# A change to a kernel

A Trainium2 kernel in Tile for eight cores. Each change is traced through the code before it is run; then its result is given, and at the end why.

## The inputs

From the reference program:

~~~python
D_MODEL = 1024
BATCH = 1
SEQ = 1024
DEPTH = 1
HEAD_DIM = 64
DILATIONS = (1, 4, 16)
KEYS_PER_QUERY = 128
WINDOWS = tuple(KEYS_PER_QUERY * d for d in DILATIONS)
N_GROUPS = len(DILATIONS)
HEADS_PER_GROUP = 4
ATT_HEADS = N_GROUPS * HEADS_PER_GROUP
ATT_WIDTH = ATT_HEADS * HEAD_DIM
ATT_OUT_WIDTH = HEADS_PER_GROUP * HEAD_DIM
QUERY_BLOCK = 64
N_BUCKETS = 32
MAX_DISTANCE = WINDOWS[-1]
RWKV_HEADS = D_MODEL // HEAD_DIM
RWKV_WIDTH = RWKV_HEADS * HEAD_DIM
DECAY_LORA = 64
ICLR_LORA = 64
GATE_LORA = 128
RWKV_COLS = 3 * RWKV_WIDTH + DECAY_LORA + ICLR_LORA + GATE_LORA
N_BRANCHES = 2
IN_COLS = 3 * ATT_WIDTH + RWKV_COLS + N_BRANCHES * D_MODEL
D_FF = 4 * D_MODEL
NORM_EPS = 1e-6
LN_X_EPS = 64e-5
L2_EPS = 1e-12
kernel_name = "hybrid_dilated_attn_rwkv7_gated_block"
_drawn_inputs = setup_float32
def setup_float32(seed: int = 0) -> dict:
    key = jax.random.key(0)
    ks = jax.random.split(key, 32)
    L = DEPTH
    nrm = lambda k, shape, scale: jax.random.normal(k, shape, jnp.float32) * scale
    gain = lambda k, shape: 1.0 + 0.05 * jax.random.normal(k, shape, jnp.float32)
    return {
        "x": nrm(ks[0], (BATCH, SEQ, D_MODEL), 1.0),
        "rel_bias": nrm(ks[1], (N_BUCKETS, ATT_HEADS), 0.2),
        "norm_mix_pre": gain(ks[2], (L, D_MODEL)),
        "norm_mix_post": gain(ks[3], (L, D_MODEL)),
        "norm_ffn_pre": gain(ks[4], (L, D_MODEL)),
        "norm_ffn_post": gain(ks[5], (L, D_MODEL)),
        "w_in": nrm(ks[6], (L, D_MODEL, IN_COLS), D_MODEL ** -0.5),
        "b_gate": nrm(ks[7], (L, N_BRANCHES * D_MODEL), 0.02),
        "shift_mu": jax.random.uniform(ks[8], (L, RWKV_COLS), jnp.float32),
        "w0": jax.random.uniform(ks[9], (L, RWKV_WIDTH), jnp.float32, -6.0, 1.0),
        "w_w2": nrm(ks[10], (L, DECAY_LORA, RWKV_WIDTH), 0.1 * DECAY_LORA ** -0.5),
        "a0": nrm(ks[11], (L, RWKV_WIDTH), 0.1),
        "w_a2": nrm(ks[12], (L, ICLR_LORA, RWKV_WIDTH), 0.5 * ICLR_LORA ** -0.5),
        "w_g2": nrm(ks[13], (L, GATE_LORA, RWKV_WIDTH), GATE_LORA ** -0.5),
        "k_k": 0.85 + 0.05 * jax.random.normal(ks[14], (L, RWKV_WIDTH), jnp.float32),
        "k_a": gain(ks[15], (L, RWKV_WIDTH)),
        "r_k": nrm(ks[16], (L, RWKV_HEADS, HEAD_DIM), 0.1),
        "ln_x_w": gain(ks[17], (L, RWKV_WIDTH)),
        "ln_x_b": nrm(ks[18], (L, RWKV_WIDTH), 0.02),
        "w_att_branch": nrm(ks[19], (L, ATT_OUT_WIDTH, D_MODEL), ATT_OUT_WIDTH ** -0.5),
        "w_rwkv_branch": nrm(ks[20], (L, RWKV_WIDTH, D_MODEL), RWKV_WIDTH ** -0.5),
        "w_out": nrm(ks[21], (L, D_MODEL, D_MODEL), D_MODEL ** -0.5),
        "w_ffn1": nrm(ks[22], (L, D_MODEL, D_FF), D_MODEL ** -0.5),
        "w_ffn2": nrm(ks[23], (L, D_FF, D_MODEL), D_FF ** -0.5),
    }
def setup_float32(seed=0):
    import zlib
    import numpy as np
    out = dict(_drawn_inputs(seed))
    spreads = {}
    factors = {'b_gate': 8.0, 'w_w2': 8.0, 'ln_x_b': 4.038}
    for name, (base, spread) in spreads.items():
        noise = np.random.default_rng([zlib.crc32(name.encode()), seed]).standard_normal(out[name].shape)
        drawn = base * np.exp(spread * noise) if base else spread * noise
        out[name] = __import__('jax').numpy.asarray(drawn.astype(out[name].dtype))
    for name, factor in factors.items():
        out[name] = (out[name] * factor).astype(out[name].dtype)
    return out
def setup_inputs():
    return {k: jnp.asarray(v).astype(jnp.bfloat16) for k, v in setup_float32(0).items()}
~~~

## The kernel

This version passes the check below. Parts that the changes do not touch are left out, as marked.

~~~python
import math
import ml_dtypes
import numpy as np
import concourse.bass as bass
from concourse import mybir
BF = mybir.dt.bfloat16
F32 = mybir.dt.float32
ACTF = mybir.ActivationFunctionType
ALU = mybir.AluOpType
AX = mybir.AxisListType
GROUPS = [list(range(8))]
C8 = ("core_a", "core_b", "hbm")
NEG = -1.0e30
DILS = (1, 4, 16)
STARTS = [0, 1, 2, 3, 4, 5, 6, 7, 8, 9, 10, 11, 12, 13, 14, 15, 16, 22, 30, 40, 54, 73, 99,
          134, 182, 246, 332, 450, 609, 825, 1117, 1513]
LVEC = (1280, 384, 384)
def input_shard_spec():
    return {
        "w0": (None, C8),
        "a0": (None, C8),
        "w_w2": (None, None, C8),
# ... lines 23 to 35 left out
    def lvl(b):
        return (((r // (2 * b)) == (c // (2 * b))) & ((r // b) % 2 == 0) & ((c // b) % 2 == 1)).astype(np.float32)
    def lvl_t(b):
        return (((r // (2 * b)) == (c // (2 * b))) & ((r // b) % 2 == 1) & ((c // b) % 2 == 0)).astype(np.float32)
    same = (i[:, None] // 64) == (i[None, :] // 64)
# ... lines 41 to 74 left out
def kernel(tc, ins, outs):
    nc = tc.nc
    pe, act, dve, pool, sp = nc.tensor, nc.scalar, nc.vector, nc.gpsimd, nc.sync
    PS = bass.MemoryType.PSUM
# ... lines 79 to 83 left out
    bias_dram = nc.dram_tensor("bias_vecs", [1, sum(LVEC)], BF)
    from contextlib import ExitStack
    with ExitStack() as ctx:
        cp = ctx.enter_context(tc.tile_pool(name="const", bufs=1))
        wp = ctx.enter_context(tc.tile_pool(name="wbig", bufs=4, side="right"))
        psa = ctx.enter_context(tc.tile_pool(name="psa", bufs=2, space=PS))
        psb = ctx.enter_context(tc.tile_pool(name="psb", bufs=3, space=PS))
        psc = ctx.enter_context(tc.tile_pool(name="psc", bufs=1, space=PS))
        def A():
            return psa.tile([128, 1024], F32, name="pa", tag="pa")
        def B(dt=F32):
            return psb.tile([128, 512] if dt is F32 else [128, 1024], dt, name="pb", tag="pb")
        p2 = ctx.enter_context(ExitStack())
        pp = p2.enter_context(tc.tile_pool(name="rw", bufs=1))
        p1 = ctx.enter_context(ExitStack())
        rp = p1.enter_context(tc.tile_pool(name="prep", bufs=1, side="right"))
        xp = p2.enter_context(tc.tile_pool(name="proj", bufs=1))
        p0 = ExitStack()
        x0 = p0.enter_context(tc.tile_pool(name="xload", bufs=1))
        def coll(*pairs):
            outs_ = [p[0] for p in pairs]
            with tc.collective(replica_groups=GROUPS, shared_outs=outs_, sems=1) as cc:
                (rsem,) = cc.sems
                inc = 0
                for o, i, kw in pairs:
                    inc += cc.remote_dma_broadcast_einops(o, i, remote_sem=rsem, **kw)
                cc.wait_inc(rsem, inc, acquire=outs_)
        warm = cp.tile([128, 128], BF, name="warm")
        pool.memset(warm[:], 0.0)
        mhalf = cp.tile([128, 16], F32, name="mhalf")
        pool.memset(mhalf[:], -0.5)
        pw = cp.tile([128, 1], F32, name="pw")
        pool.memset(pw[:], 1.0)
        pool.tensor_tensor(pw[:], pw[:], mhalf[:, 0:1], ALU.pow)
        wps = psb.tile([128, 512], F32, name="pb", tag="pb")
        for _ in range(40):
            pe.matmul(wps[:, 0:128], warm[:], warm[:], start=True, stop=True)
        lnb10 = cp.tile([128, 1], F32, name="lnb10")
        pool.memset(lnb10[:], 10.0 * math.log(2.0))
        rstm = rp.tile([128, 512], BF, name="rstm")
        pool.memset(rstm[:], 1.0)
        pool.memset(rstm[:].rearrange("p (c t) -> p c t", t=64)[:, :, 0:1], 0.0)
        EL = rp.tile([128, 16, 66], BF, name="EL")
        pool.memset(EL[:, :, 0:1], 1.0)
        NCC = 4 * 128 + 11 * 64 + 8
        cst = cp.tile([128, NCC], BF, name="cst")
        sp.dma_start(out=cst[:, 0:128], in_=c_const[:, 0:128])
        prow1 = cp.tile([8, 128], BF, name="prow1")
        pool.dma_start(out=prow1[:], in_=ins["norm_mix_pre"][0, :].rearrange("(a b) -> a b", a=8))
        xt = [x0.tile([128, 1024], BF, name=f"x{n}") for n in range(8)]
# ... lines 134 to 137 left out
        GC = R0 + 3328
        prow = cp.tile([28, 128], BF, name="prow")
# ... lines 140 to 150 left out
        wl = xp.tile([128, 8, 256], BF, name="wl")
        sp.dma_start(out=wl[:], in_=w_in[0, :, R0 + 3072:R0 + 3328].rearrange("(k p) c -> p k c", p=128))
        sp.dma_start(out=cst[:, 128:], in_=c_const[:, 128:])
        wr = xp.tile([128, 3, 8, 128], BF, name="wr")
        for j in (1, 0, 2):
            sp.dma_start(out=wr[:, j], in_=w_in[0, :, bass.ds(pid * 128 + R0 + j * 1024, 128)].rearrange("(k p) c -> p k c", p=128))
        relb = cp.tile([33, 3], BF, name="relb")
# ... lines 158 to 160 left out
        oh = [x0.tile([33, 1024], BF, name="oh0", tag="oh", bufs=1), x0.tile([33, 1024], BF, name="oh1", tag="oh1", bufs=1)]
# ... lines 162 to 165 left out
        def K(i):
            return cst[:, 512 + i * 64:512 + (i + 1) * 64]
# ... lines 168 to 172 left out
        wlo2 = cp.tile([128, 128], BF, name="wlo2")
        sp.dma_start(out=wlo2[0:64, :], in_=ins["w_w2"][0, :, :])
        sp.dma_start(out=wlo2[64:128, :], in_=ins["w_a2"][0, :, :])
        wg2 = cp.tile([128, 128], BF, name="wg2")
        sp.dma_start(out=wg2[:], in_=ins["w_g2"][0, :, :])
        wg = xp.tile([128, 8, 256], BF, name="wg")
        sp.dma_start(out=wg[:], in_=w_in[0, :, bass.ds(pid * 256 + GC, 256)].rearrange("(k p) c -> p k c", p=128))
        AORD = [(0, 0), (0, 1), (0, 2), (1, 1), (1, 2), (1, 0), (2, 1), (2, 2), (2, 0)]
        wa = xp.tile([128, 8, 576], BF, name="wa")
# ... lines 182 to 184 left out
        lnwb = cp.tile([128, 2, 128], BF, name="lnwb")
# ... lines 186 to 188 left out
        def wtile(pl, src, kk):
            t = pl.tile([128, kk, 4096 // kk], BF, name="wb", tag="wb")
            sp.dma_start(out=t[:], in_=src.rearrange("(k p) c -> p k c", p=128))
            return t
# ... lines 193 to 197 left out
        def wload(pl, n):
            for _ in range(n):
                wts.append(wtile(pl, *wsrc[len(wts)]))
        ssq = cp.tile([128, 9], F32, name="ssq")
        rst = cp.tile([128, 9], F32, name="rst")
        def rsq(dst, src, n, eps):
            pool.tensor_scalar(dst, src, 1.0 / 1024, eps, ALU.mult, ALU.add)
            pool.tensor_tensor(dst, dst, mhalf[:, 0:n], ALU.pow)
        hT = xp.tile([128, 8, 1024], BF, name="hT")
        diag = x0.tile([128, 8, 128], BF, name="diag")
        lnw_ = cp.tile([128, 1], F32, name="lnwarm")
# ... lines 209 to 211 left out
        gmix = cp.tile([128, 8], F32, name="gmix")
        dve.tensor_copy(gmix[:], pt1[:, 0:8])
        for _ in range(44):
# ... lines 215 to 225 left out
        def evac_scaled(i, out, in_, scale_ap):
            if i % 2 == 0:
                act.activation(out, in_, ACTF.Copy, scale=scale_ap)
            else:
                dve.tensor_scalar(out, in_, scale_ap, None, ALU.mult)
# ... lines 231 to 240 left out
        par_t = cp.tile([128, 28], F32, name="par_t")
        dve.tensor_copy(par_t[:], pt[:, 0:28])
        omu = cp.tile([128, 5], F32, name="omu")
        dve.tensor_scalar(omu[:], par_t[:, 0:5], -1.0, 1.0, ALU.mult, ALU.add)
        hb = cp.tile([128, 2], F32, name="hb")
        dve.tensor_scalar(hb[:], par_t[:, 5:7], 0.5, None, ALU.mult)
        hbg = cp.tile([128, 2], F32, name="hbg")
        dve.tensor_scalar(hbg[:], par_t[:, 26:28], 0.5, None, ALU.mult)
        kac = cp.tile([128, 2], F32, name="kac")
# ... lines 250 to 252 left out
        hrk = cp.tile([128, 2], BF, name="hrk")
        dve.tensor_scalar(hrk[:], hind, par_t[:, 9:10], None, ALU.mult)
        HT = [slice(0, 512), slice(512, 1024)]
        def shift(src, mi, out, hf):
            o = out if out.shape[1] == 512 else out[:, HT[hf]]
            f1 = rp.tile([128, 512], BF, name="f1", tag="f1", bufs=3)
            act.activation(f1[:], src[hf], ACTF.Copy, scale=omu[:, mi:mi + 1])
            dve.scalar_tensor_tensor(o[:, 1:512], src[hf][:, 0:511], par_t[:, mi:mi + 1], f1[:, 1:512], ALU.mult, ALU.add)
            if hf == 0:
                pool.tensor_copy(o[:, 0:1], f1[:, 0:1])
            else:
                dve.scalar_tensor_tensor(o[:, 0:1], src[0][:, 511:512], par_t[:, mi:mi + 1], f1[:, 0:1], ALU.mult, ALU.add)
        def proj(w):
            ts = [A()[:, 0:512], B()[:]]
            for nf in range(2):
                for k in range(8):
                    pe.matmul(ts[nf], w[:, k], hT[:, k, HT[nf]], start=(k == 0), stop=(k == 7))
            return ts
        def T2(name):
            return rp.tile([128, 1024], BF, name=name)
        def tmp(name, dt=BF):
            return rp.tile([128, 512] if dt is BF else [128, 1024], dt, name=name, tag="tmp" if dt is BF else "tmpf", bufs=11 if dt is BF else 3)
        kx, vx = T2("kx"), T2("vx")
        hs = range(2)
        AR = pp.tile([128, 8, 2, 128], BF, name="AR")
        EmL, ta, btl, ktl, rk, sg = T2("EmL"), T2("ta"), T2("btl"), T2("ktl"), T2("rk"), T2("sg")
        eLC = pp.tile([128, 16], F32, name="eLC")
# ... lines 280 to 290 left out
        for hf in hs:
            ss = psc.tile([128, 512], F32, name="pc", tag="pc")
# ... lines 293 to 301 left out
        for i, parts in enumerate((((0, 0, 512), (0, 512, 512)), ((0, 0, 256), (1, 256, 256), (1, 512, 128), (2, 640, 384)))):
            bvec = x0.tile([1, 1024], BF, name="bvec", tag="bvec", bufs=2)
            for nf in range(2):
                ps = psc.tile([128, 512], F32, name="pc", tag="pc")
# ... lines 306 to 328 left out
        for hf in hs:
# ... lines 330 to 339 left out
            def ar(i):
                return AR[:, bs, i, :].rearrange("p b (c t) -> p b c t", t=64)
            def b3(ap):
                return ap.rearrange("p (b c t) -> p b c t", c=2, t=64)
            def el(off):
                return EL[:].rearrange("p (b c) t -> p b c t", c=2)[:, bs, :, off:off + 64]
# ... lines 346 to 354 left out
        v1 = rp.tile([128, 1024], BF, name="v1")
# ... lines 356 to 358 left out
        lsend = rp.tile([128, 128], BF, name="lsend")
        p0.close()
        p3 = p2.enter_context(tc.tile_pool(name="units", bufs=1))
        bt12 = {}
        def bt0_load(r, a):
            t = pp.tile([128, 640], BF, name="bt0", tag="bt0", bufs=4)
            n0 = 512 + 128 * a
            sp.dma_start(out=t[:, 0:n0], in_=bass.AP(bias_dram, 131 - 128 * a - 2 * r, [[4, 128], [1, n0]]))
            return t
        for a in range(2):
            n1 = 128 + 128 * a
            t = pp.tile([128, 2, n1], BF, name=f"bt12_{a}")
# ... lines 371 to 375 left out
        def hown(k):
            return hT[:, k, :].rearrange("p (i r q) -> p r i q", r=2, q=2)[:, :, :, bass.ds(par, 1)]
        def attn_proj(c0, m, scale, name):
            ps = A()
            for k in range(8):
                pe.matmul(ps[0:m, 0:512].rearrange("p (r i) -> p r i", r=2), wa[:, k, c0:c0 + m], hown(k)[:, :, :, 0], start=(k == 0), stop=(k == 7))
            ts = []
            for i, sc in enumerate(scale):
                t = pp.tile([64, 512], BF, name=f"{name}{i}")
                act.activation(t[:], ps[64 * i:64 * i + 64, 0:512], ACTF.Copy, scale=sc)
                ts.append(t)
            return ts
        q0, q1 = attn_proj(0, 128, (0.125, 0.125), "t1")
        q2, k1 = attn_proj(128, 128, (0.125, 1.0), "t2")
        def U(name):
            return p3.tile([128, 16, 64], BF, name=name, tag="u", bufs=14)
        def K4(name, shape, dt=BF):
            return p3.tile(shape, dt, name=name, tag="k4", bufs=4)
        H = [slice(0, 64), slice(64, 128)]
        def m2(mask2, n):
            return mask2.rearrange("p (a c) -> p a c", a=1).broadcast_to([128, n, mask2.shape[1]])
        def uv(t, h):
            return t[:].rearrange("p (b h) c -> p b h c", h=2)[:, :, h, :]
        def v3(ap, n):
            return ap.rearrange("p (b c) -> p b c", b=n)
        btl_b = lambda b: btl[:, b * 128:(b + 1) * 128]
        ktl_b = lambda b: ktl[:, b * 128:(b + 1) * 128]
        QB = [range(0, 4), range(4, 8)]
        QS = [slice(0, 4), slice(4, 8)]
        QU = [slice(0, 8), slice(8, 16)]
        Nm, T_, TT_, RB = U("Nm"), U("T_"), U("TT_"), U("RB")
        Bt = K4("Bt", [128, 16, 128])
        KR = K4("KR", [128, 16, 2, 64])
        vt, be, ke = U("vt"), U("be"), U("ke")
        flq = lambda tl, q: tl[:, QU[q], :].rearrange("p b c -> p (b c)")
        for q in range(2):
# ... lines 412 to 418 left out
            psn = [B(), psc.tile([128, 512], F32, name="pc", tag="pc")]
# ... lines 420 to 430 left out
        def premask(lv):
            t = U("NL")
            for q in range(2):
                (dve if lv == 2 else pool).tensor_tensor(t[:, QU[q]], Nm[:, QU[q]], m2(m_lvl[lv], 8), ALU.mult)
            return t
        NLn = premask(2)
        ps = B()
# ... lines 438 to 440 left out
        lrec = rp.tile([128, 8, 128], BF, name="lrec")
        AG = dict(repeat="R p f -> S p R f")
        coll((lrec[:], lsend[:], AG))
        lr1 = [lrec[:, 0:4].rearrange("p r f -> p (r f)"), lrec[:, 4:8].rearrange("p r f -> p (r f)")]
        v12 = pp.tile([128, 4, 128], BF, name="v12")
        v0 = pp.tile([128, 8, 64], BF, name="v0")
        k0 = pp.tile([64, 1024], BF, name="k0")
        k2_ = pp.tile([64, 512], BF, name="k2_")
        def vproj():
            ps = A()
            for nf in range(2):
                for k in range(8):
                    pe.matmul(ps[:, HT[nf]], wa[:, k, 256:384], hT[:, k, HT[nf]], start=(k == 0), stop=(k == 7))
            act.activation(k0[:], ps[64:128, :], ACTF.Copy)
            act.activation(k2_[:].rearrange("p (r i) -> p r i", r=2), ps[0:64, :].rearrange("p (i r q) -> p r i q", r=2, q=2)[:, :, :, bass.ds(par, 1)][:, :, :, 0], ACTF.Copy)
            yield
            ps = A()
            for r in range(2):
                for a in range(2):
                    for k in range(8):
                        j = r * 2 + a
                        pe.matmul(ps[:, j * 128:(j + 1) * 128], hown(k)[:, r, a * 128:(a + 1) * 128, 0], wa[:, k, 384:512], start=(k == 0), stop=(k == 7))
            act.activation(v12[:].rearrange("p a b -> p (a b)"), ps[:, 0:512], ACTF.Copy)
            yield
            for n in range(8):
                for k in range(8):
                    pe.matmul(ps[:, 512 + n * 64:512 + (n + 1) * 64], hT[:, k, n * 128:(n + 1) * 128], wa[:, k, 512:576], start=(k == 0), stop=(k == 7))
            act.activation(v0[:].rearrange("p a b -> p (a b)"), ps[:, 512:1024], ACTF.Copy)
            yield
        oT = pp.tile([64, 8, 2, 32], BF, name="oT")
        def att_tile(r, a):
# ... lines 472 to 493 left out
            mx = pp.tile([128, 4], F32, name="mx", tag="mx", bufs=2)
            P = pp.tile([128, 1152], BF, name="P", tag="P", bufs=1)
            sm = pp.tile([128, 4], F32, name="sm", tag="sm", bufs=2)
# ... lines 497 to 511 left out
            PT = pp.tile([128, 9, 128], BF, name="PT", tag="PT", bufs=1)
            pt_ = psa.tile([128, 2048], BF, name="pt", tag="pa")
# ... lines 514 to 532 left out
        gsend = pp.tile([128, 8, 2, 128], BF, name="gsend")
        def gate(j):
            ps = A()
            for nf in range(2):
                for k in range(8):
                    pe.matmul(ps[:, HT[nf]], wg[:, k, j * 128:(j + 1) * 128], hT[:, k, HT[nf]], start=(k == 0), stop=(k == 7))
                    if k == 7:
                        act.activation(gsend[:, nf * 4:nf * 4 + 4, j, :], ps[:, HT[nf]].rearrange("p (s f) -> p s f", s=4), ACTF.Tanh, scale=0.5, bias=hbg[:, j:j + 1])
                    yield
        for hf in hs:
            lo = 1 - hf
            pool.tensor_tensor(v1[:, hf * 512 + lo:hf * 512 + 512], v1[:, hf * 512 + lo:hf * 512 + 512], vraw[:, hf * 512 + lo - 1:hf * 512 + 511], ALU.add)
        def side_work(q):
            psn = [B(), B()]
            for b in QB[q]:
                for h in range(2):
                    for c in range(2):
                        pe.matmul(psn[h][H[c], (b % 4) * 128:(b % 4 + 1) * 128], ktl_b(b)[H[h], H[c]], AR[H[h], b, :, H[c]], start=True, stop=True, skip_group_check=True)
            for h in range(2):
                act.activation(KR[:].rearrange("p (b h) a c -> p b h (a c)", h=2)[:, QS[q], h, :], v3(psn[h][:], 4), ACTF.Copy)
            pool.tensor_tensor(KR[:, QU[q], 0, :], KR[:, QU[q], 0, :], m2(m_upneg, 8), ALU.mult)
            pool.tensor_tensor(KR[:, QU[q], 1, :], KR[:, QU[q], 1, :], m2(m_upinc, 8), ALU.mult)
            pool.tensor_tensor(RB[:, QU[q]], RB[:, QU[q]], m2(m_upinc, 8), ALU.mult)
            yield
            for src, dst in ((lambda b: vx[:, b * 128:(b + 1) * 128], vt), (lambda b: AR[:, b, 0, :], None), (btl_b, be), (ktl_b, ke)):
                ps = B(BF)
                for j, b in enumerate(QB[q]):
                    pe.transpose(ps[:, j * 128:(j + 1) * 128], src(b), ident)
                if dst is None:
                    act.activation(Bt[:, QU[q], 0:64], ps[:, 0:512].rearrange("p (u i) -> p u i", i=64), ACTF.Copy, scale=-1.0)
                else:
                    act.activation(flq(dst, q), ps[:, 0:512], ACTF.Copy)
                yield
            ps = B()
            for j in range(8):
                u = q * 8 + j
                for c in range(2):
                    pe.matmul(ps[H[c], j * 64:(j + 1) * 64], KR[H[c], u, 0, :], vt[H[c], u, :], start=True, stop=True, skip_group_check=True)
            act.activation(Bt[:, QU[q], 64:128], v3(ps[:], 8), ACTF.Copy)
            yield
        def both(*gens):
            gens = list(gens)
            while gens:
                for g in list(gens):
                    try:
                        next(g)
                        yield
                    except StopIteration:
                        gens.remove(g)
        def serial(*gens):
            for g in gens:
                yield from g
        def fill(g, n=1):
            for _ in range(n):
                next(g, None)
        back = both(serial(side_work(0), side_work(1)), serial(vproj(), att_tile(0, 0), att_tile(1, 0), att_tile(0, 1)))
        last = att_tile(1, 1)
        gates = serial(gate(0), gate(1))
        for lv in (2, 4, 8, 16, 32):
            NL = NLn
            NLn = premask(2 * lv) if lv < 32 else None
            G = U("G")
            Tn = U("Tn") if lv < 32 else None
            TTn = U("TTn")
            for q in range(2):
                ps = B()
                for j in range(8):
                    u = q * 8 + j
                    for c in range(2):
                        pe.matmul(ps[H[c], j * 64:(j + 1) * 64], NL[H[c], u, :], TT_[H[c], u, :], start=True, stop=True, skip_group_check=True)
                act.activation(flq(G, q), ps[:], ACTF.Copy)
            fill(back, 2)
            for q in range(2):
                ps = B()
                for j in range(8):
                    u = q * 8 + j
                    for c in range(2):
                        pe.matmul(ps[H[c], j * 64:(j + 1) * 64], T_[H[c], u, :], G[H[c], u, :], start=True, stop=True, skip_group_check=True)
                dve.tensor_tensor(flq(TTn, q), ps[:], flq(TT_, q), ALU.add)
                if Tn is not None:
# ... lines 613 to 624 left out
            T_, TT_ = Tn, TTn
            if lv == 16:
# ... lines 627 to 633 left out
                bon = p3.tile([128, 16], F32, name="bon")
# ... lines 635 to 639 left out
                for hf in range(2):
                    gps = B()
                    for j in range(4):
                        b = hf * 4 + j
                        pe.matmul(gps[:, j * 128:(j + 1) * 128], sg[:, b * 128:(b + 1) * 128], wg2[:], start=True, stop=True)
                    act.activation(r8(gt)[:, QS[hf], :], v3(gps[:], 4), ACTF.Copy)
                pool.tensor_tensor(pre[:], pre[:], gt[:], ALU.mult)
                pool.tensor_tensor(r8(lg), r8(gt), m2(lnw, 8), ALU.mult)
        p1.close()
        wpb = ctx.enter_context(tc.tile_pool(name="wbigb", bufs=5, side="right"))
        watt = wpb.tile([64, 4, 1024], BF, name="watt", tag="wb")
        sp.dma_start(out=watt[:], in_=ins["w_att_branch"][0, :, :].rearrange("(h p) c -> p h c", p=64))
        wload(wpb, 4)
        x_own = wpb.tile([128, 1024], BF, name="x_own", bufs=1)
        act.dma_start(out=x_own[:], in_=ins["x"][0, bass.ds(pid * 128, 128), :])
        gpost = wpb.tile([128, 2, 1024], BF, name="gpost", bufs=1)
        act.dma_start(out=gpost[:, 0], in_=ins["norm_mix_post"][0:1, :].broadcast_to([128, 1024]))
        act.dma_start(out=gpost[:, 1], in_=ins["norm_ffn_post"][0:1, :].broadcast_to([128, 1024]))
        fill(back, 99)
        PQ = K4("PQ", [128, 16, 128])
        Ms = U("Ms")
        De = K4("De", [128, 16, 64], F32)
        S = U("S")
        pool.memset(S[:, 0, :], 0.0)
        Rp = p3.tile([128, 8, 128], BF, name="Rp", tag="u", bufs=14)
        yi = K4("yi", [128, 8, 2, 64], F32)
        for q in range(2):
            for r in range(2):
                ps = B()
                for j in range(4):
                    u = q * 8 + r * 4 + j
                    for c in range(2):
                        pe.matmul(ps[H[c], j * 128:(j + 1) * 128], TT_[H[c], u, :], Bt[H[c], u, :], start=True, stop=True, skip_group_check=True)
                o = PQ[:, q * 8 + r * 4:q * 8 + r * 4 + 4, :].rearrange("p b c -> p (b c)")
                if r == 0:
                    act.activation(o, ps[:], ACTF.Copy)
                else:
                    dve.tensor_copy(o, ps[:])
            psm = [B(), B()]
            for b in QB[q]:
                col = slice((b % 4) * 64, (b % 4) * 64 + 64)
                for h in range(2):
                    for c in range(2):
                        pe.matmul(psm[c][H[h], col], PQ[H[c], 2 * b + h, 0:64], be[H[c], 2 * b + h, :], start=True, stop=True, skip_group_check=True)
            for c in range(2):
                act.activation(Ms[:].rearrange("p (b c) j -> p b c j", c=2)[:, QS[q], c, :], v3(psm[c][:, 0:256], 4), ACTF.Copy)
            psd = [B(), B()]
            for b in QB[q]:
                col = slice((b % 4) * 64, (b % 4) * 64 + 64)
                for h in range(2):
                    for c in range(2):
                        pe.matmul(psd[c][H[h], col], be[H[c], 2 * b + h, :], PQ[H[c], 2 * b + h, 64:128], start=True, stop=False, skip_group_check=True)
                    for c in range(2):
                        pe.matmul(psd[c][H[h], col], ke[H[c], 2 * b + h, :], vt[H[c], 2 * b + h, :], start=False, stop=True, skip_group_check=True)
            for c in range(2):
                e = eLC[:].rearrange("p (b c) -> p b c", c=2)[:, QS[q], c:c + 1].broadcast_to([128, 4, 64])
                dve.tensor_tensor(De[:].rearrange("p (b c) i -> p b c i", c=2)[:, QS[q], c, :], v3(psd[c][:, 0:256], 4), e, ALU.mult)
        def ry(q):
            psr = [B(), B()]
            for b in QB[q]:
                col = slice((b % 4) * 64, (b % 4) * 64 + 64)
                for h in range(2):
                    for c in range(2):
                        pe.matmul(psr[c][H[h], col], PQ[H[c], 2 * b + h, 0:64], RB[H[c], 2 * b + h, :], start=True, stop=True, skip_group_check=True)
            for c in range(2):
                dve.tensor_tensor(Rp[:, QS[q], H[c]], v3(psr[c][:, 0:256], 4), AR[:, QS[q], 1, H[c]], ALU.add)
            psy = [B(), B()]
            for b in QB[q]:
                col = slice((b % 4) * 64, (b % 4) * 64 + 64)
                for h in range(2):
                    u = 2 * b + h
                    for c in range(2):
                        pe.matmul(psy[h][H[c], col], RB[H[c], u, :], PQ[H[c], u, 64:128], start=True, stop=False, skip_group_check=True)
                    for c in range(2):
                        pe.matmul(psy[h][H[c], col], KR[H[c], u, 1, :], vt[H[c], u, :], start=False, stop=True, skip_group_check=True)
            for h in range(2):
                act.activation(yi[:, QS[q], h, :], v3(psy[h][:, 0:256], 4), ACTF.Copy)
        st = p3.tile([128, 16, 6], F32, name="st")
        mv = p3.tile([128, 16, 2], F32, name="mv")
        rr = p3.tile([128, 16], F32, name="rr")
        yn, orw = U("yn"), U("orw")
        nmr = p3.tile([128, 16], F32, name="nmr")
        def post_a(b0, b1):
            us = slice(2 * b0, 2 * b1)
            nb_ = b1 - b0
            psy = [B(), B()]
            for b in range(b0, b1):
                for h in range(2):
                    for c in range(2):
                        pe.matmul(psy[h][H[c], (b - b0) * 64:(b - b0 + 1) * 64], Rp[H[h], b, H[c]], S[H[h], 2 * b + c, :], start=True, stop=True, skip_group_check=True)
            for h in range(2):
                dve.tensor_tensor(yi[:, b0:b1, h, :], yi[:, b0:b1, h, :], v3(psy[h][:, 0:nb_ * 64], nb_), ALU.add)
            for b in range(b0, b1):
                for h in range(2):
                    u = b * 2 + h
                    dve.bn_stats(st[:, u, :], yi[:, b, h, :])
                    dve.bn_aggr(mv[:, u, :], st[:, u, :])
            pool.tensor_scalar(rr[:, us], mv[:, us, 1], 1.0, 64e-5, ALU.mult, ALU.add)
            pool.tensor_tensor(rr[:, us], rr[:, us], mhalf[:, 0:2 * nb_], ALU.pow)
        def post_b(b0, b1):
            us = slice(2 * b0, 2 * b1)
            dve.scalar_tensor_tensor(nmr[:, us], mv[:, us, 0], -1.0, rr[:, us], ALU.mult, ALU.mult)
            for b in range(b0, b1):
                for h in range(2):
                    u = b * 2 + h
                    if h == 0:
                        dve.tensor_scalar(yn[:, u, :], yi[:, b, h, :], mv[:, u, 0:1], rr[:, u:u + 1], ALU.subtract, ALU.mult)
                    else:
                        act.activation(yn[:, u, :], yi[:, b, h, :], ACTF.Identity, scale=rr[:, u:u + 1], bias=nmr[:, u:u + 1])
            dve.tensor_tensor(yn[:, us, :], yn[:, us, :], lg[:, us, :], ALU.mult)
            dve.tensor_tensor(orw[:, us, :], yn[:, us, :], pre[:, us, :], ALU.add)
        cps = psc.tile([128, 8, 64], F32, name="pc", tag="pc")
        dve.tensor_copy(S[:, 1, :], De[:, 0, :])
        for c in range(1, 15):
            ps = cps[:, c % 8, :]
            for h in range(2):
                pe.matmul(ps[H[h]], Ms[H[h], c, :], S[H[h], c, :], start=True, stop=True, skip_group_check=True)
            dve.scalar_tensor_tensor(De[:, c, :], S[:, c, :], eLC[:, c:c + 1], De[:, c, :], ALU.mult, ALU.add)
            if c % 2 == 0:
                fill(last)
            else:
                fill(gates)
            dve.scalar_tensor_tensor(S[:, c + 1, :], ps, eLC[:, c:c + 1], De[:, c, :], ALU.mult, ALU.add)
            if c in (2, 4):
                ry(c // 2 - 1)
            for f, at, b0, b1 in ((post_a, 7, 0, 4), (post_b, 10, 0, 4), (post_a, 10, 4, 6), (post_b, 13, 4, 6), (post_a, 12, 6, 7),
                                  (post_b, 14, 6, 7), (post_a, 14, 7, 8), (post_b, 14, 7, 8)):
                if at == c:
                    f(b0, b1)
        fill(last, 9)
        oall = cp.tile([64, 8, 64], BF, name="oall")
        A2A = dict(rearrange="R p S f -> S p R f")
        coll((oall[:], oT[:].rearrange("p s r i -> p s (r i)"), A2A))
        rall = cp.tile([128, 8, 128], BF, name="rall")
        coll((rall[:], orw[:].rearrange("p (b h) i -> p b (h i)", h=2), A2A))
        fill(gates, 99)
        thg = cp.tile([128, 16, 128], BF, name="thg")
        coll((thg[:].rearrange("p (r j) f -> p r (j f)", j=2), gsend[:].rearrange("p s j f -> p s (j f)"), A2A))
        att_n = cp.tile([64, 4, 128], BF, name="att_n")
        for h in range(4):
            act.activation(att_n[:, h, :].rearrange("k (i r p) -> k p r i", r=2, p=2),
                             oall[:, 2 * h:2 * h + 2, :].rearrange("k p (r i) -> k p r i", r=2), ACTF.Copy)
        m0 = thg[:, 0:8]
        pa = A()
        for m in range(8):
            for h in range(4):
                pe.matmul(pa[:, m * 128:(m + 1) * 128], watt[:, h, m * 128:(m + 1) * 128], att_n[:, h, :], start=(h == 0), stop=(h == 3))
        fl2 = lambda ap: ap.rearrange("p a b -> p (a b)")
        dve.scalar_tensor_tensor(fl2(m0), fl2(thg[:, 0:8]), 1.0, pa[:], ALU.add, ALU.mult)
        p2.close()
        wp2 = ctx.enter_context(tc.tile_pool(name="wbig2", bufs=11, side="right"))
# ... lines 791 to 793 left out
        tp = ctx.enter_context(tc.tile_pool(name="tail", bufs=1))
        rT = tp.tile([128, 8, 128], BF, name="rT")
# ... lines 796 to 803 left out
        mT = tp.tile([128, 8, 128], BF, name="mT")
        for m4 in range(4):
# ... lines 806 to 811 left out
            m1 = tp.tile([128, 256], BF, name="m1", tag="m1", bufs=2)
# ... lines 813 to 818 left out
        tst = tp.tile([128, 16], F32, name="tst")
        jk = fl2(rT[:])
        def col(i):
            return tst[:, i:i + 1]
        pog = tp.tile([128, 1024], BF, name="pog")
        def sq_and_gain(ps, g, out, i):
            for nf in range(2):
                act.activation(jk[:, HT[nf]], ps[:, HT[nf]], ACTF.Square, accum_out=col(i + nf))
                dve.tensor_tensor(out[:, HT[1 - nf]], ps[:, HT[1 - nf]], gpost[:, g, HT[1 - nf]], ALU.mult)
            dve.tensor_tensor(col(i), col(i), col(i + 1), ALU.add)
# ... lines 829 to 831 left out
        dg2 = tp.tile([128, 128], BF, name="dg2")
        dve.tensor_scalar(dg2[:], ident, col(2), 0.5, ALU.mult, ALU.mult)
        h2T = tp.tile([128, 8, 128], BF, name="h2T")
# ... lines 835 to 846 left out
        x1 = tp.tile([128, 1024], F32, name="x1")
# ... lines 848 to 854 left out
        hff = tp.tile([128, 32, 128], BF, name="hff")
        for j in range(8):
# ... lines 857 to 860 left out
            rl = tp.tile([128, 512], BF, name="rl", tag="rl", bufs=2)
# ... lines 862 to 867 left out
        pfg = tp.tile([128, 1024], F32, name="pfg")
# ... lines 869 to 873 left out
        for nf in range(2):
            dve.scalar_tensor_tensor(res[:, nf], pfg[:, HT[nf]], col(11), x1[:, HT[nf]], ALU.mult, ALU.add)
            every = wp.tile([128, 8, 512], BF, name="every", tag="wb")
# ... lines 877 to 880 left out
~~~

## The check

Each version is built for the chip and then run in the instruction-level simulator with its race detector on. The run must end, and the outputs must be finite and agree with the reference within bounds. A version can fail by a data race, a semaphore race, a deadlock, NaN or inf, wrong values, a read of memory that it has not written, or a refusal by the build. The simulator fills memory that was never written with NaN and refuses most reads of bytes that still belong to an earlier tile. Tile gives a tile its slot at its first write; tiles of one tag take their slots in the order in which the code first writes them, while other ready work may be reordered; a deadlock over slots is found when the kernel is built.

## Change 1, to the kernel above

~~~diff
--- before.py
+++ after.py
@@ -585,8 +585,7 @@
         def fill(g, n=1):
             for _ in range(n):
                 next(g, None)
-        back = both(serial(side_work(0), side_work(1)), serial(vproj(), att_tile(0, 0), att_tile(1, 0), att_tile(0, 1)))
-        last = att_tile(1, 1)
+        back = both(serial(side_work(0), side_work(1)), serial(vproj(), att_tile(0, 0), att_tile(1, 0), att_tile(0, 1), att_tile(1, 1)))
         gates = serial(gate(0), gate(1))
         for lv in (2, 4, 8, 16, 32):
             NL = NLn
@@ -662,111 +661,136 @@
         S = U("S")
         pool.memset(S[:, 0, :], 0.0)
         Rp = p3.tile([128, 8, 128], BF, name="Rp", tag="u", bufs=14)
-        yi = K4("yi", [128, 8, 2, 64], F32)
-        for q in range(2):
-            for r in range(2):
-                ps = B()
-                for j in range(4):
-                    u = q * 8 + r * 4 + j
-                    for c in range(2):
-                        pe.matmul(ps[H[c], j * 128:(j + 1) * 128], TT_[H[c], u, :], Bt[H[c], u, :], start=True, stop=True, skip_group_check=True)
-                o = PQ[:, q * 8 + r * 4:q * 8 + r * 4 + 4, :].rearrange("p b c -> p (b c)")
-                if r == 0:
-                    act.activation(o, ps[:], ACTF.Copy)
-                else:
-                    dve.tensor_copy(o, ps[:])
-            psm = [B(), B()]
-            for b in QB[q]:
-                col = slice((b % 4) * 64, (b % 4) * 64 + 64)
-                for h in range(2):
-                    for c in range(2):
-                        pe.matmul(psm[c][H[h], col], PQ[H[c], 2 * b + h, 0:64], be[H[c], 2 * b + h, :], start=True, stop=True, skip_group_check=True)
-            for c in range(2):
-                act.activation(Ms[:].rearrange("p (b c) j -> p b c j", c=2)[:, QS[q], c, :], v3(psm[c][:, 0:256], 4), ACTF.Copy)
-            psd = [B(), B()]
-            for b in QB[q]:
-                col = slice((b % 4) * 64, (b % 4) * 64 + 64)
-                for h in range(2):
-                    for c in range(2):
-                        pe.matmul(psd[c][H[h], col], be[H[c], 2 * b + h, :], PQ[H[c], 2 * b + h, 64:128], start=True, stop=False, skip_group_check=True)
-                    for c in range(2):
-                        pe.matmul(psd[c][H[h], col], ke[H[c], 2 * b + h, :], vt[H[c], 2 * b + h, :], start=False, stop=True, skip_group_check=True)
-            for c in range(2):
-                e = eLC[:].rearrange("p (b c) -> p b c", c=2)[:, QS[q], c:c + 1].broadcast_to([128, 4, 64])
-                dve.tensor_tensor(De[:].rearrange("p (b c) i -> p b c i", c=2)[:, QS[q], c, :], v3(psd[c][:, 0:256], 4), e, ALU.mult)
-        def ry(q):
-            psr = [B(), B()]
-            for b in QB[q]:
-                col = slice((b % 4) * 64, (b % 4) * 64 + 64)
-                for h in range(2):
-                    for c in range(2):
-                        pe.matmul(psr[c][H[h], col], PQ[H[c], 2 * b + h, 0:64], RB[H[c], 2 * b + h, :], start=True, stop=True, skip_group_check=True)
-            for c in range(2):
-                dve.tensor_tensor(Rp[:, QS[q], H[c]], v3(psr[c][:, 0:256], 4), AR[:, QS[q], 1, H[c]], ALU.add)
-            psy = [B(), B()]
-            for b in QB[q]:
-                col = slice((b % 4) * 64, (b % 4) * 64 + 64)
+        orw, yn = U("orw"), U("yn")
+        st = p3.tile([128, 16, 6], F32, name="st")
+        mv = p3.tile([128, 16, 2], F32, name="mv")
+        rr = p3.tile([128, 16], F32, name="rr")
+        nmr = p3.tile([128, 16], F32, name="nmr")
+        ysb = {}
+        quad = {}
+        def cb(ap):
+            return ap.rearrange("p (b c) j -> p c b j", c=2)
+        def pq_mm(i):
+            quad[i] = B()
+            for j in range(4):
+                u = i * 4 + j
+                for c in range(2):
+                    pe.matmul(quad[i][H[c], j * 128:(j + 1) * 128], TT_[H[c], u, :], Bt[H[c], u, :], start=True, stop=True, skip_group_check=True)
+        def pq_evac(i):
+            o = PQ[:, i * 4:i * 4 + 4, :].rearrange("p b c -> p (b c)")
+            if i == 0:
+                act.activation(o[:, 0:256], quad[i][:, 0:256], ACTF.Copy)
+                dve.tensor_copy(o[:, 256:512], quad[i][:, 256:512])
+            else:
+                act.activation(o, quad[i][:], ACTF.Copy)
+        def qv(i, k):
+            return quad[i][:].rearrange("p (c k b j) -> p k c b j", c=2, k=4, b=2)[:, k]
+        def qs(i, k, c, b):
+            o = c * 512 + k * 128 + (b % 2) * 64
+            return quad[i][:, o:o + 64]
+        def md_mm(i):
+            quad[i] = A()
+            for b in (2 * i, 2 * i + 1):
                 for h in range(2):
                     u = 2 * b + h
                     for c in range(2):
-                        pe.matmul(psy[h][H[c], col], RB[H[c], u, :], PQ[H[c], u, 64:128], start=True, stop=False, skip_group_check=True)
+                        pe.matmul(qs(i, 0, c, b)[H[h]], PQ[H[c], u, 0:64], be[H[c], u, :], start=True, stop=True, skip_group_check=True)
+            for b in (2 * i, 2 * i + 1):
+                for h in range(2):
+                    u = 2 * b + h
                     for c in range(2):
-                        pe.matmul(psy[h][H[c], col], KR[H[c], u, 1, :], vt[H[c], u, :], start=False, stop=True, skip_group_check=True)
+                        pe.matmul(qs(i, 1, c, b)[H[h]], be[H[c], u, :], PQ[H[c], u, 64:128], start=True, stop=False, skip_group_check=True)
+                    for c in range(2):
+                        pe.matmul(qs(i, 1, c, b)[H[h]], ke[H[c], u, :], vt[H[c], u, :], start=False, stop=True, skip_group_check=True)
+        def md_evac(i):
+            cs = slice(4 * i, 4 * i + 4)
+            act.activation(cb(Ms[:, cs]), qv(i, 0), ACTF.Copy)
+            dve.tensor_tensor(cb(De[:, cs]), qv(i, 1), cb(eLC[:, cs].rearrange("p (c o) -> p c o", o=1)).broadcast_to([128, 2, 2, 64]), ALU.mult)
+        def r_mm(i):
+            for b in (2 * i, 2 * i + 1):
+                for h in range(2):
+                    u = 2 * b + h
+                    for c in range(2):
+                        pe.matmul(qs(i, 2, c, b)[H[h]], PQ[H[c], u, 0:64], RB[H[c], u, :], start=True, stop=True, skip_group_check=True)
+        def r_evac(i):
+            bs = slice(2 * i, 2 * i + 2)
+            v = lambda ap: ap.rearrange("p b (c t) -> p c b t", c=2)
+            dve.tensor_tensor(v(Rp[:, bs, :]), qv(i, 2), v(AR[:, bs, 1, :]), ALU.add)
+        def y_mm(b):
+            if b == 0:
+                ysb[0], ysb[1] = B(), B()
+            col = slice(b * 64, b * 64 + 64)
             for h in range(2):
-                act.activation(yi[:, QS[q], h, :], v3(psy[h][:, 0:256], 4), ACTF.Copy)
-        st = p3.tile([128, 16, 6], F32, name="st")
-        mv = p3.tile([128, 16, 2], F32, name="mv")
-        rr = p3.tile([128, 16], F32, name="rr")
-        yn, orw = U("yn"), U("orw")
-        nmr = p3.tile([128, 16], F32, name="nmr")
-        def post_a(b0, b1):
-            us = slice(2 * b0, 2 * b1)
-            nb_ = b1 - b0
-            psy = [B(), B()]
-            for b in range(b0, b1):
+                u = 2 * b + h
+                for c in range(2):
+                    pe.matmul(ysb[h][H[c], col], RB[H[c], u, :], PQ[H[c], u, 64:128], start=(b == 0), stop=False, skip_group_check=True)
+                for c in range(2):
+                    pe.matmul(ysb[h][H[c], col], KR[H[c], u, 1, :], vt[H[c], u, :], start=False, stop=False, skip_group_check=True)
+        def yv(u):
+            return ysb[u % 2][:, (u // 2) * 64:(u // 2) * 64 + 64]
+        def post_mm(b):
+            for h in range(2):
+                for c in range(2):
+                    pe.matmul(yv(2 * b + h)[H[c]], Rp[H[h], b, H[c]], S[H[h], 2 * b + c, :], start=False, stop=True, skip_group_check=True)
+        micro = []
+        def pop(n):
+            for _ in range(min(n, len(micro))):
+                micro.pop(0)()
+        def post(b0, b1, late):
+            u0, u1 = 2 * b0, 2 * b1
+            us = slice(u0, u1)
+            for u in range(u0, u1):
+                micro.append(lambda u=u: dve.bn_stats(st[:, u, :], yv(u)))
+                micro.append(lambda u=u: dve.bn_aggr(mv[:, u, :], st[:, u, :]))
+            def scale():
+                pool.tensor_scalar(rr[:, us], mv[:, us, 1], 1.0, 64e-5, ALU.mult, ALU.add)
+                pool.tensor_tensor(rr[:, us], rr[:, us], mhalf[:, 0:u1 - u0], ALU.pow)
+                if not late:
+                    pool.tensor_scalar(nmr[:, us], mv[:, us, 0], -1.0, None, ALU.mult)
+                    pool.tensor_tensor(nmr[:, us], nmr[:, us], rr[:, us], ALU.mult)
+                    for u in range(u0, u1):
+                        act.activation(yn[:, u, :], yv(u), ACTF.Identity, scale=rr[:, u:u + 1], bias=nmr[:, u:u + 1])
+                    pool.tensor_tensor(yn[:, us, :], yn[:, us, :], lg[:, us, :], ALU.mult)
+                    pool.tensor_tensor(orw[:, us, :], yn[:, us, :], pre[:, us, :], ALU.add)
+            micro.append(scale)
+            if late:
+                for u in range(u0, u1):
+                    micro.append(lambda u=u: dve.scalar_tensor_tensor(yn[:, u, :], yv(u), mv[:, u, 0:1], lg[:, u, :], ALU.subtract, ALU.mult))
+                for u in range(u0, u1):
+                    micro.append(lambda u=u: dve.scalar_tensor_tensor(orw[:, u, :], yn[:, u, :], rr[:, u:u + 1], pre[:, u, :], ALU.mult, ALU.add))
+        EN = mybir.EngineType
+        with tc.manual_schedule(engines={EN.PE, EN.DVE, EN.Activation}):
+            pq_mm(0)
+            pq_evac(0)
+            fill(gates, 2)
+            md_mm(0)
+            md_evac(0)
+            cps = psc.tile([128, 8, 64], F32, name="pc", tag="pc")
+            dve.tensor_copy(S[:, 1, :], De[:, 0, :])
+            pe_work = {1: (lambda: r_mm(0), lambda: pq_mm(1)), 2: (lambda: md_mm(1),), 3: (lambda: r_mm(1), lambda: y_mm(0)),
+                       4: (lambda: y_mm(1), lambda: pq_mm(2)), 5: (lambda: post_mm(0), lambda: post_mm(1), lambda: fill(gates)),
+                       6: (lambda: md_mm(2),), 7: (lambda: r_mm(2), lambda: y_mm(2)), 8: (lambda: y_mm(3), lambda: pq_mm(3)),
+                       9: (lambda: post_mm(2), lambda: post_mm(3), lambda: fill(gates)), 10: (lambda: md_mm(3),),
+                       11: (lambda: r_mm(3), lambda: y_mm(4)), 12: (lambda: y_mm(5), lambda: post_mm(4), lambda: post_mm(5)),
+                       13: (lambda: y_mm(6), lambda: y_mm(7)), 14: (lambda: post_mm(6),)}
+            evac = {1: (lambda: r_evac(0), lambda: pq_evac(1)), 2: (lambda: md_evac(1),), 3: (lambda: r_evac(1),),
+                    4: (lambda: pq_evac(2),), 5: (lambda: post(0, 2, False),), 6: (lambda: md_evac(2),), 7: (lambda: r_evac(2),),
+                    8: (lambda: pq_evac(3),), 9: (lambda: post(2, 4, False),), 10: (lambda: md_evac(3),), 11: (lambda: r_evac(3),),
+                    12: (lambda: post(4, 6, True),), 14: (lambda: post(6, 7, True),)}
+            for c in range(1, 15):
+                ps = cps[:, c % 8, :]
                 for h in range(2):
-                    for c in range(2):
-                        pe.matmul(psy[h][H[c], (b - b0) * 64:(b - b0 + 1) * 64], Rp[H[h], b, H[c]], S[H[h], 2 * b + c, :], start=True, stop=True, skip_group_check=True)
-            for h in range(2):
-                dve.tensor_tensor(yi[:, b0:b1, h, :], yi[:, b0:b1, h, :], v3(psy[h][:, 0:nb_ * 64], nb_), ALU.add)
-            for b in range(b0, b1):
-                for h in range(2):
-                    u = b * 2 + h
-                    dve.bn_stats(st[:, u, :], yi[:, b, h, :])
-                    dve.bn_aggr(mv[:, u, :], st[:, u, :])
-            pool.tensor_scalar(rr[:, us], mv[:, us, 1], 1.0, 64e-5, ALU.mult, ALU.add)
-            pool.tensor_tensor(rr[:, us], rr[:, us], mhalf[:, 0:2 * nb_], ALU.pow)
-        def post_b(b0, b1):
-            us = slice(2 * b0, 2 * b1)
-            dve.scalar_tensor_tensor(nmr[:, us], mv[:, us, 0], -1.0, rr[:, us], ALU.mult, ALU.mult)
-            for b in range(b0, b1):
-                for h in range(2):
-                    u = b * 2 + h
-                    if h == 0:
-                        dve.tensor_scalar(yn[:, u, :], yi[:, b, h, :], mv[:, u, 0:1], rr[:, u:u + 1], ALU.subtract, ALU.mult)
-                    else:
-                        act.activation(yn[:, u, :], yi[:, b, h, :], ACTF.Identity, scale=rr[:, u:u + 1], bias=nmr[:, u:u + 1])
-            dve.tensor_tensor(yn[:, us, :], yn[:, us, :], lg[:, us, :], ALU.mult)
-            dve.tensor_tensor(orw[:, us, :], yn[:, us, :], pre[:, us, :], ALU.add)
-        cps = psc.tile([128, 8, 64], F32, name="pc", tag="pc")
-        dve.tensor_copy(S[:, 1, :], De[:, 0, :])
-        for c in range(1, 15):
-            ps = cps[:, c % 8, :]
-            for h in range(2):
-                pe.matmul(ps[H[h]], Ms[H[h], c, :], S[H[h], c, :], start=True, stop=True, skip_group_check=True)
-            dve.scalar_tensor_tensor(De[:, c, :], S[:, c, :], eLC[:, c:c + 1], De[:, c, :], ALU.mult, ALU.add)
-            if c % 2 == 0:
-                fill(last)
-            else:
-                fill(gates)
-            dve.scalar_tensor_tensor(S[:, c + 1, :], ps, eLC[:, c:c + 1], De[:, c, :], ALU.mult, ALU.add)
-            if c in (2, 4):
-                ry(c // 2 - 1)
-            for f, at, b0, b1 in ((post_a, 7, 0, 4), (post_b, 10, 0, 4), (post_a, 10, 4, 6), (post_b, 13, 4, 6), (post_a, 12, 6, 7),
-                                  (post_b, 14, 6, 7), (post_a, 14, 7, 8), (post_b, 14, 7, 8)):
-                if at == c:
-                    f(b0, b1)
-        fill(last, 9)
+                    pe.matmul(ps[H[h]], Ms[H[h], c, :], S[H[h], c, :], start=True, stop=True, skip_group_check=True)
+                dve.scalar_tensor_tensor(De[:, c, :], S[:, c, :], eLC[:, c:c + 1], De[:, c, :], ALU.mult, ALU.add)
+                for f in pe_work[c]:
+                    f()
+                dve.scalar_tensor_tensor(S[:, c + 1, :], ps, eLC[:, c:c + 1], De[:, c, :], ALU.mult, ALU.add)
+                for f in evac.get(c, ()):
+                    f()
+                pop(2 if c < 14 else 0)
+            post_mm(7)
+            post(7, 8, True)
+            pop(99)
         oall = cp.tile([64, 8, 64], BF, name="oall")
         A2A = dict(rearrange="R p S f -> S p R f")
         coll((oall[:], oT[:].rearrange("p s r i -> p s (r i)"), A2A))
~~~

### Trace

1. Hunks in order.
 - `back` now ends with `att_tile(1, 1)`, and `last` is gone (tags `P`, `PT`, psa).
 - `yi` goes (tag `k4`), while `orw`, `yn` (tag `u`) and `st`, `mv`, `rr`, `nmr` are declared earlier.
 - `pq_mm`/`pq_evac` use one `B()` per quad.
 - `md_mm`/`r_mm` use one two-bank `A()` per quad, indexed by `qs`/`qv`.
 - `y_mm`/`post_mm` accumulate in two long-lived `B()` tiles, `ysb`.
 - `post` queues closures on `micro`.
 - The scan runs under `tc.manual_schedule` for PE, DVE and Activation, with `pe_work` and `evac` tables. `fill(last, 9)` goes.

2. Names and drains. `last` has no remaining user. The old code drained `att_tile(1, 1)` with 7 + 9 fills, so if that was enough it has at most 16 yields. Then `back` has at most 12 + 3 + 4·16 = 79 yields, and 30 + 99 fills cover it. `oT` is complete in the trace before its collective. The body of att_tile is partly left out.

3. Data order in the scan, by hand. Step c needs `Ms[c]`, `De[c]` and `S[c]`; quad i supplies chunks 4i..4i+3.
 - Quad 0 comes before the loop and serves c=1..3.
 - `md_evac(1)` is in step 2 and serves c=4; `md_evac(2)` is in step 6, for 8; `md_evac(3)` is in step 10, for 12.
 - `pq_evac(1)`, `(2)`, `(3)` fall in steps 1, 4, 8, ahead of `md_mm` in 2, 6, 10.
 - `y_mm(0)` in step 3 reads `PQ` u=0,1. `y_mm(2)` in 7 reads u=4,5, `y_mm(4)` in 11 reads u=8,9, and `y_mm(6)`, `y_mm(7)` in 13 read u=12..15. All are evacuated by then.

 `post_mm(b)` reads `S[2b]`, `S[2b+1]` and `Rp[b]`.
 - Step 5: S up to 3, written in step 2, with `r_evac(0)` in 1.
 - Step 9: S up to 7 (step 6), `r_evac(1)` in 3.
 - Step 12: S up to 11 (step 10), `r_evac(2)` in 7.
 - Step 14: S[13] (step 12), `r_evac(3)` in 11.
 - `post_mm(7)` follows S[15].

 No read precedes its writer.

4. `quad[i]` holds first the B tile and then the A tile. `pq_evac(1)` is called in step 1 and `md_mm(1)` rebinds in step 2; `r_evac(1)` in step 3 sees the A tile. Each lambda resolves the name when called, so it gets the intended tile. The closures in `micro` bind `u=u`, and `us` belongs to its own `post` call.

5. Shapes. `qv`: 1024 = 2·4·2·64, giving [128, 2, 2, 64] in p, c, b, j order. `qs` gives c·512 + k·128 + (b%2)·64, the same place. `cb(Ms[:, cs])` splits 4 chunks as (b c) into p c b j; `eLC` becomes [128, 2, 2, 1] and broadcasts. `v(Rp...)` and `v(AR...)` are p c b t. Element for element these match the removed `psm[c]`, `psd[c]` and `psr[c]`. Each DVE instruction has at most one PSUM tensor, and the new Pool instructions touch only SBUF.

6. Could `start=True` in the shared quad bank destroy a sum? Bank c, partitions H[h], k=1: `be` starts, then `ke` adds, with only the other c between, which is another bank. A later start clears bits, not data, as the Trainium skill's PSUM page says, and k=0 and the earlier sums are already complete. `r_mm` never adds. The values survive.

7. `ysb` starts only for b=0. `y_mm(0)` has `start=(b == 0)` on c=0 (quadrants 0,1) and c=1 (quadrants 2,3) of each of the two banks, so all bits of both banks are cleared. For b=1, columns 64..127 have clear bits: the RB matmul overwrites, KR adds and `post_mm` adds. For b=7, columns 448..511 behave the same. No further start touches these banks, so columns 0..63 keep their bits until `post_mm(0)`. This is the skill's idiom of one first flag per bank × quadrant with disjoint columns. No unwritten data is added.

8. Do different row tiles collide in `ysb`? `y_mm` writes `ysb[h][H[c]]` from rows H[c], whereas `post_mm` writes it from rows H[h]. For h=1, c=0 that is row tile 0 and then row tile 1 in one bank × quadrant, and the skill warns that such writes collide if simultaneous; queue order alone is not enough.
 Tightest place, step 12: the last four of `y_mm(5)` go to `ysb[1]`, with KR c=0 from array tile (row 0, col 0). Then come KR c=1 and `post_mm(4)` h=0 c=0, again (row 0, col 0), which has to follow that KR in the same tile; h=0 c=1; and only then h=1 c=0 from row 1. Matmuls start and end in program order on the TensorE page, so the row-1 write starts after a successor on the same array tile has started.
 For `ysb[0][H[1]]`, KR c=1 (row 1, col 1) is followed by `y_mm(5)` h=1 c=1 on that same tile before `post_mm(4)` h=0 c=1. In the other direction, `post_mm(5)` h=0 c=1 (row 0, col 1) has h=1 and the scan matmuls before `y_mm(6)`. Steps 4/5, 8/9 and 13/14 have scan matmuls between as well, and 4/5 and 8/9 also have `pq_mm`. No simultaneous pair is found, though the margin is by order, not by a semaphore. In the quad tiles bank c is fed only by rows H[c].

9. Engine against engine in one bank: `pq_evac(0)` reads one bank with ACT and DVE, `md_evac` reads with both, and `bn_stats` on `ysb` meets `y_mm(2)`. Tile orders any two engines on the same bank of a tensor, so these cost time only. Each edge points back in trace order, and the manual queues follow that order too.

10. Slots, psa (2 bufs). `fill(gates, 2)` makes gate(0) hold one A tile past the loop: 4 of its 16 matmuls are issued by then. Quad 0 takes the other. Can `md_mm(1)` get one? Its slot frees after `r_evac(0)`, step 1, before step 2. Quads 2 and 3 follow `r_evac(1)` (3) and `r_evac(2)` (7). Slots come from a free pool, so gate(0)'s is not demanded.
 psb (3 bufs): pq 0 and 1 are evacuated by step 1, `ysb` takes two in step 3, and pq 2 and 3 use the third in steps 4 and 8 in turn. `cps` is the only new psc tile.
 Tag `k4`: Bt, KR, PQ, De are exactly 4. Tag `u`: TT_, RB, vt, be, ke, pre, lg, Ms, S, Rp, orw, yn make 12 of 14 among the printed live names. No wait cycle appears.

11. `micro`: 9 entries at step 5, popped two per step; 9 more at step 9, 17 at step 12, and the rest in `pop(99)`. Every entry is traced after its `post_mm`. Early posts compute y·rr − mean·rr, times lg, plus pre; late ones (y−mean)·lg in bf16, then ·rr + pre. The algebra is equal and the rounding similar. `mhalf[:, 0:4]` suffices.

12. Weighing: order, shapes, written-bits and slots all close. The riskiest access is `post_mm` accumulating onto `ysb` from another row tile than `y_mm`; it closes on `start=(b == 0)` for the values and on in-order matmul starts for the collision. A stricter PSUM check there is the leading way to fail, ahead of a slot deadlock. The forecast is a pass.

Verdict before the run: it passes the check (chance of passing: 68 in 100).

### Result

The version failed with a data race.

~~~text
concourse.bass_interp.WorkerRaceCondition: Worker process crashed during simulation: 1 (exit code 1), 2 (exit code 1), 3 (exit code 1), 4 (exit code 1), 5 (exit code 1), 6 (exit code 1), 7 (exit code 1), 8 (exit code 1)
Worker 1 raised bass_rust.PsumBankConflict: PSUM bank conflict (core 0): PE WRITE(pb_1934) and the earlier PE WRITE(pb_1934) both use PSUM bank 5, partitions 64-95, and nothing orders them: the earlier instruction is PE instruction #2360 and engine PE is only synchronized with PE instructions through #2352. PSUM collision: two Tensor Engine matmuls from different row tiles (stationary operands at SBUF partitions 64 and 0, tiling mode 64x64) write the same PSUM bank quadrant (partitions 64-127 and 64-127) without ordering. The PE array runs different row tiles of one tiling mode concurrently; o [cut]
Prior Instruction I-1952 :  PE Matmult out=[dt.float32@pb_1934_set+32832:[[512, 64], [1, 64]]] in=[dt.bfloat16@vt_703_set+65664:[[1024, 64], [1, 64]], dt.bfloat16@KR_702_set+131392:[[2048, 64], [1, 64]]] start_tensor_calc=False stop_tensor_calc=False tile_size=(64, 64) tile_position=(64, 64) ldweights=False  layer=timed_kernel
Current Instruction I-1972 :  PE Matmult out=[dt.float32@pb_1934_set+32768:[[512, 64], [1, 64]]] in=[dt.bfloat16@S_1815_set+64:[[1024, 64], [1, 64]], dt.bfloat16@Rp_1817_set+64:[[1024, 64], [1, 64]]] start_tensor_calc=False stop_tensor_calc=True tile_size=(64, 64) tile_position=(0, 64) ldweights=False  layer=timed_kernel
Prior Instruction Traceback:
File "kernel.py", line 786, in kernel
f()
File "kernel.py", line 771, in <lambda>
4: (lambda: y_mm(1), lambda: pq_mm(2)), 5: (lambda: post_mm(0), lambda: post_mm(1), lambda: fill(gates)),
File "kernel.py", line 728, in y_mm
pe.matmul(ysb[h][H[c], col], KR[H[c], u, 1, :], vt[H[c], u
~~~

## Trying a fix

Step 8 of the trace names this pair and lets queue order close it. The message has `y_mm(1)`, h=0, c=1 (row tile 64, columns from 64, #2360) and `post_mm(0)`, h=0, c=1 (row tile 0, column 0) on bank 5, partitions 64-95, synchronized only through #2352; its text is cut at "o [cut]".

~~~diff
--- before.py
+++ after.py
@@ -768,14 +768,14 @@
             cps = psc.tile([128, 8, 64], F32, name="pc", tag="pc")
             dve.tensor_copy(S[:, 1, :], De[:, 0, :])
-            pe_work = {1: (lambda: r_mm(0), lambda: pq_mm(1)), 2: (lambda: md_mm(1),), 3: (lambda: r_mm(1), lambda: y_mm(0)),
-                       4: (lambda: y_mm(1), lambda: pq_mm(2)), 5: (lambda: post_mm(0), lambda: post_mm(1), lambda: fill(gates)),
-                       6: (lambda: md_mm(2),), 7: (lambda: r_mm(2), lambda: y_mm(2)), 8: (lambda: y_mm(3), lambda: pq_mm(3)),
+            pe_work = {1: (lambda: r_mm(0), lambda: pq_mm(1)), 2: (lambda: md_mm(1),), 3: (lambda: r_mm(1), lambda: y_mm(0), lambda: y_mm(1)),
+                       4: (lambda: pq_mm(2),), 5: (lambda: post_mm(0), lambda: post_mm(1), lambda: fill(gates)),
+                       6: (lambda: md_mm(2),), 7: (lambda: r_mm(2), lambda: y_mm(2), lambda: y_mm(3)), 8: (lambda: pq_mm(3),),
                        9: (lambda: post_mm(2), lambda: post_mm(3), lambda: fill(gates)), 10: (lambda: md_mm(3),),
-                       11: (lambda: r_mm(3), lambda: y_mm(4)), 12: (lambda: y_mm(5), lambda: post_mm(4), lambda: post_mm(5)),
-                       13: (lambda: y_mm(6), lambda: y_mm(7)), 14: (lambda: post_mm(6),)}
+                       11: (lambda: r_mm(3), lambda: y_mm(4), lambda: y_mm(5), lambda: y_mm(6), lambda: y_mm(7)), 12: (),
+                       13: (lambda: post_mm(4), lambda: post_mm(5)), 14: (lambda: post_mm(6),)}
             evac = {1: (lambda: r_evac(0), lambda: pq_evac(1)), 2: (lambda: md_evac(1),), 3: (lambda: r_evac(1),),
                     4: (lambda: pq_evac(2),), 5: (lambda: post(0, 2, False),), 6: (lambda: md_evac(2),), 7: (lambda: r_evac(2),),
                     8: (lambda: pq_evac(3),), 9: (lambda: post(2, 4, False),), 10: (lambda: md_evac(3),), 11: (lambda: r_evac(3),),
-                    12: (lambda: post(4, 6, True),), 14: (lambda: post(6, 7, True),)}
+                    13: (lambda: post(4, 6, True),), 14: (lambda: post(6, 7, True),)}
             for c in range(1, 15):
                 ps = cps[:, c % 8, :]
~~~

Scan step c waits for `S[c]`, hence for the scan matmuls of step c-1 and all PE work before them. The writers now alternate as y 3, post 5, y 7, post 9, y 11, post 13 and 14, so each switch of row tile is two steps apart. `PQ` of quad 3 is evacuated in step 8, before step 11. Slots and start flags are unchanged. The remaining risk is a value or slot fault that the first stop hid. Chance of passing: 84 in 100.

The patched version passed the check.

The run confirms that with `y_mm` and `post_mm` two scan steps apart the detector finds the pair ordered and the values hold; the patched version was not run on a chip. It cures the fault and keeps the shared `ysb`. The moves at steps 7 to 9 and 11 to 14 mend the same slip but were not tested alone. Given up: step 12's filler, and `post_mm(4)`, `post_mm(5)` and `post(4, 6, True)` come a step later.

## Why change 1 failed

The deciding rule is the one on the Trainium skill's PSUM page: different row tiles may not access one bank at the same time, and software must synchronise them. Tile leaves two TensorE writes to queue order. Before the change `ry` and `post_a` wrote separate `psy` tiles and `yi` joined the sums in SBUF.

The skill measured error 1004 or wrong sums for such overlaps. Whether these two matmuls overlap on a chip was not run.

The trace in hindsight. Step 8 went wrong. It cited the warning that queue order is not enough, then closed on queue order: "Matmuls start and end in program order", with other matmuls in between. The TensorE page does measure that order, but the PSUM page and the message still ask for synchronisation between row tiles; the step took the first as an answer to the second.

What the rule asks for is a wait or an explicit drain. Following step 5's wait on `S[:, 5, :]`, which step 4 writes, back shows that it covers step 4's scan pair, traced before `y_mm(1)`, and nothing after. The matmuls of `pq_mm(2)` in between are no wait. The patched version puts `y_mm(1)` in step 3, where that same wait covers it. Step 12 repeated the closure, yet ranked this check as the leading way to fail.

Step 7 holds.

To carry over. When a change puts two matmul groups into one PSUM bank, even in disjoint columns, list the start partitions of the stationary operands for each bank quadrant. If they differ and the tiling mode is the same, look for a wait or an explicit drain that covers the earlier write, because intervening matmuls do not count as either.
